# A change to a kernel

A Trainium2 kernel in raw Bass. Each change is traced through the code before it is run; then its result is given, and at the end why.

## The inputs

From the reference program:

~~~python
D_MODEL = 1024
BATCH = 1
SEQ = 256
DEPTH = 2
HEAD_DIM = 64
N_HEADS_A = 8
N_HEADS_B = 8
WIDTH_AB = (N_HEADS_A + N_HEADS_B) * HEAD_DIM
IN_AB = 3 * WIDTH_AB + N_HEADS_B
DILATED_CONFIGS = ((128, 1), (512, 4), (2048, 16))
ROPE_THETA = 500000.0
ROPE_DIM = HEAD_DIM // 4
BLOCK = 128
HGRN_EXPAND = 128
N_HEADS_C = D_MODEL // HGRN_EXPAND
HGRN_DK = HGRN_EXPAND
HGRN_DV = D_MODEL // N_HEADS_C
HGRN_CHUNK = 64
D_FF = 2816
N_EXPERTS = 8
TOP_K = 2
D_FF_EXPERT = 3584
N_EVEN = (DEPTH + 1) // 2
N_ODD = DEPTH // 2
EPS = 1e-6
kernel_name = "hybrid_dilated_fox_hgrn2_moe"
_drawn_inputs = setup_inputs
def setup_inputs(seed: int = 0) -> dict:
    key = jax.random.key(seed)
    ks = jax.random.split(key, 20)
    def w(k, shape, fan_in):
        return jax.random.normal(k, shape, jnp.float32) * fan_in ** -0.5
    def gain(k, shape):
        return 1.0 + 0.02 * jax.random.normal(k, shape, jnp.float32)
    x = jax.random.normal(ks[0], (BATCH, SEQ, D_MODEL), jnp.float32)
    offsets = jax.random.randint(ks[1], (BATCH, 1), 0, 4096, dtype=jnp.int32)
    positions = offsets + jnp.arange(SEQ, dtype=jnp.int32)[None, :]
    return {
        "x": x,
        "positions": positions,
        "norm_mix": gain(ks[2], (DEPTH, D_MODEL)),
        "norm_ffn": gain(ks[3], (DEPTH, D_MODEL)),
        "w_in_ab": w(ks[4], (N_EVEN, D_MODEL, IN_AB), D_MODEL),
        "fgate_bias": 3.0 + 0.5 * jax.random.normal(ks[5], (N_EVEN, N_HEADS_B), jnp.float32),
        "w_out_ab": w(ks[6], (N_EVEN, WIDTH_AB, D_MODEL), WIDTH_AB),
        "w_in_c": w(ks[7], (N_ODD, D_MODEL, 4 * D_MODEL), D_MODEL),
        "lower_bounds": 0.1 * jax.random.normal(ks[8], (DEPTH, D_MODEL), jnp.float32),
        "gnorm_c": gain(ks[9], (N_ODD, HGRN_DV)),
        "w_out_c": w(ks[10], (N_ODD, D_MODEL, D_MODEL), D_MODEL),
        "w_gate_ffn": w(ks[11], (N_EVEN, D_MODEL, D_FF), D_MODEL),
        "w_up_ffn": w(ks[12], (N_EVEN, D_MODEL, D_FF), D_MODEL),
        "w_down_ffn": w(ks[13], (N_EVEN, D_FF, D_MODEL), D_FF),
        "router": w(ks[14], (N_ODD, D_MODEL, N_EXPERTS), D_MODEL),
        "w_gate_moe": w(ks[15], (N_ODD, N_EXPERTS, D_MODEL, D_FF_EXPERT), D_MODEL),
        "w_up_moe": w(ks[16], (N_ODD, N_EXPERTS, D_MODEL, D_FF_EXPERT), D_MODEL),
        "w_down_moe": w(ks[17], (N_ODD, N_EXPERTS, D_FF_EXPERT, D_MODEL), D_FF_EXPERT),
        "norm_final": gain(ks[18], (D_MODEL,)),
    }
def setup_inputs(seed=0):
    import zlib
    import numpy as np
    out = dict(_drawn_inputs(seed))
    spreads = {}
    factors = {}
    for name, (base, spread) in spreads.items():
        noise = np.random.default_rng([zlib.crc32(name.encode()), seed]).standard_normal(out[name].shape)
        drawn = base * np.exp(spread * noise) if base else spread * noise
        out[name] = __import__('jax').numpy.asarray(drawn.astype(out[name].dtype))
    for name, factor in factors.items():
        out[name] = (out[name] * factor).astype(out[name].dtype)
    return out
~~~

## The kernel

This version passes the check below. Parts that the changes do not touch are left out, as marked.

~~~python
from contextlib import ExitStack
import numpy as np
import concourse.bass as bass
from concourse import mybir
ALU = mybir.AluOpType
ACT = mybir.ActivationFunctionType
F32 = mybir.dt.float32
F32R = mybir.dt.float32r
I32 = mybir.dt.int32
U32 = mybir.dt.uint32
AX_X = mybir.AxisListType.X
P = 128
SEQ = 256
T = SEQ // P
D = 1024
KD = D // P
HD = 64
NHA = 8
NHB = 8
# ... lines 20 to 26 left out
NE = 8
FFE = 3584
EPS = 1e-6
# ... lines 30 to 36 left out
C_ID, C_PERM, C_MA, C_MB, C_RST, C_FREQ, C_TRI, C_ONE, C_SLOT, C_IOTA, C_END = np.cumsum(
# ... lines 38 to 41 left out
    half = ROPE_DIM // 2
# ... lines 43 to 82 left out
def trunk(nc, x, positions, norm_mix, norm_ffn, w_in_ab, fgate_bias, w_out_ab, w_in_c, lower_bounds,
# ... lines 84 to 104 left out
    turn = [0]
    def enqueue_pair(name, c, w):
        for half in range(2):
# ... lines 108 to 114 stand in the diff
        enqueue_pair("oab", c, w_oab)
    sa, sb_, sd = (turn[0] % SPLIT, (turn[0] + 1) % SPLIT, (turn[0] + 2) % SPLIT)
    def enqueue_ff(kind, g):
# ... lines 118 to 143 left out
    with ExitStack() as ctx:
        def sb(name, shape, dt=F32):
            return ctx.enter_context(nc.sbuf_tensor(name, shape, dt))
        sems = {}
        def sem(name):
            if name not in sems:
                sems[name] = ctx.enter_context(nc.semaphore(name))
            return sems[name]
        consts = sb("consts", [P, C_END])
# ... lines 153 to 165 stand in the diff
        overflow = sb("overflow", [P, 2], I32)
        X = sb("X", [P, T, D])
        XN = sb("XN", [P, T, D])
        raw = sb("raw", [P, RAW, CHUNK_F])
# ... lines 170 to 172 left out
        with ExitStack() as before:
            def sb1(name, shape, dt=F32):
                return before.enter_context(nc.sbuf_tensor(name, shape, dt))
            A = [sb1(f"A{i}", [P, 2048]) for i in range(5)]
            arena = sb1("arena", [P, 3072])
            hbuf = sb1("hbuf", [P, 2, T * 256])
            gate_rows = sb1("gate_rows", [P, SEQ], F32R)
        hi_lo_e = sb("hi_lo_e", [P, SPLIT, 2, CHUNK_F], F32R)
# ... lines 181 to 186 stand in the diff
        onehot = A[1][0:NHB, 0:2048].rearrange("p (h q) -> p h q", h=NHB)
        gate_cols = hT[:, :, :, :].rearrange("p a b q -> p (a b q)").rearrange("p (h q) -> p h q", h=NHB)
        rope = arena[:, 0:6 * SEQ].rearrange("p (a q) -> p a q", a=6)
        fox = arena[0:NHB, 6 * SEQ:12 * SEQ].rearrange("p (a q) -> p a q", a=6)
# ... lines 191 to 198 left out
        gain = {"mix0": 0, "mix1": KD, "ffn0": 2 * KD, "ffn1": 3 * KD}
        NORMS = ["mix0", "ffn0", "mix1", "ffn1", "final"]
        SS, MS, RS = 0, 2, 4
        MX, SM, RI = 8, 40, 72
# ... lines 203 to 207 left out
        RAW_ROT = {"qa": hbuf[:, :, :].rearrange("p a (j q) -> p (a j) q", q=SEQ), "ka": K["a"]}
# ... lines 209 to 217 left out
        def bank_full(i):
            return sem(f"bank_full{i}")
        def bank_free(i):
            return sem(f"bank_free{i}")
        def evacuated(eng, key):
            b, use = work.where[key]
            eng.wait_ge(bank_free(b), use)
        def product(eng, key):
            b, use = work.where[key]
            eng.wait_ge(bank_full(b), use)
            return psum[b], b
        def product_of(key):
            b, use = work.where[key]
            return bank_full(b), use
# ... lines 232 to 234 left out
        def split_high(act, key):
# ... lines 236 to 239 left out
            nc.scalar.activation(parts_of(key)[0], raw[:, n % RAW, :], ACT.Copy).then_inc(sem("split_hi"), 1)
        def split_low(dve, key):
            n = position[key]
            dve.wait_ge(sem("split_hi"), n + 1)
            nc.vector.tensor_tensor(parts_of(key)[1], raw[:, n % RAW, :], parts_of(key)[0].bitcast(F32),
                                    ALU.subtract).then_inc(sem("split_lo"), 1)
# ... lines 246 to 284 left out
        PASS_START = [(0, 0, 0), (1, 0, 1), (0, 1, 2), (1, 1, 3), (2, 0, 4)]
# ... lines 286 to 296 left out
        VC = A[3][:, :].rearrange("p (t n) -> p t n", t=T)
        SG = A[4][:, :].rearrange("p (t n) -> p t n", t=T)
        LV = arena[:, 0:2048].rearrange("p (b h q) -> p b h q", b=2, h=4)
        DL = arena[:, 2048:3072].rearrange("p (h q) -> p h q", h=4)
# ... lines 301 to 308 left out
        def _(pe):
            def claim(key, turns=work):
                b, use = turns.take(key)
                if use > 1:
                    pe.wait_ge(bank_free(b), use - 1)
                return psum[b], b
            def transposed(src, name, ready):
                pe.wait_ge(*ready)
                for j in range(KD // 2):
                    ps, b = claim((name, j))
                    for kk in range(2):
                        for t in range(T):
                            k = 2 * j + kk
                            last = nc.tensor.transpose(ps[:, 256 * kk + P * t:256 * kk + P * t + P],
                                                       src[:, t, P * k:P * k + P], ident)
                    last.then_inc(bank_full(b), 1)
                for j in range(KD // 2):
                    evacuated(pe, (name, j))
# ... lines 327 to 339 left out
            def project_T_steps(name, c, out_name, turns=work):
                banks = [claim((out_name, j), turns) for j in range(2)]
                for half in range(2):
                    key = (name, c, half)
                    w = [v.rearrange("p (k n) -> p k n", k=4) for v in split(key)]
                    for j in range(4):
# ... lines 346 to 349 left out
                        if half:
                            if j % 2:
                                last.then_inc(bank_full(banks[j // 2][1]), 1)
# ... lines 353 to 364 left out
            def project_steps(name, c, out_name, turns=work):
                banks = [claim((out_name, t), turns) for t in range(T)]
                for half in range(2):
                    key = (name, c, half)
                    for t, last in enumerate(token_product(key, half, [b[0][:, :] for b in banks], 0, 0)):
                        if half:
                            last.then_inc(bank_full(banks[t][1]), 1)
# ... lines 372 to 394 left out
            pe.wait_ge(sem("consts_in"), 16)
            pe.wait_ge(sem("vecs_in"), 16 * 3)
            ps, b = claim("vecs")
# ... lines 398 to 410 stand in the diff
            for n, name in enumerate(("qa", "ka")):
                for jj in range(2):
                    evacuated(pe, (name, jj))
                    ps, b = claim(("rot", name, jj))
                    nc.tensor.matmul(ps[:, :], perm, RAW_ROT[name][:, 2 * jj:2 * jj + 2, :],
                                     start=True, stop=True).then_inc(bank_full(b), 1)
            def scores(h):
# ... lines 418 to 435 left out
                last.then_inc(bank_full(b), 1)
            def probs_T(h):
# ... lines 438 to 442 left out
                last.then_inc(bank_full(b), 1)
            def values(h):
# ... lines 445 to 457 left out
                last.then_inc(bank_full(b) if h % 2 else sem("even_values"), 1)
            def later_projections():
                yield from project_T_steps("ab", 3, "qb", beside)
                yield from project_T_steps("ab", 4, "kb", beside)
                yield from project_steps("ab", 5, "vb", beside)
# ... lines 463 to 479 left out
            transposed(XN, "ffn0", (sem("xn_ready"), 4))
            pe.wait_ge(sem("acc_free"), 4)
            for g in range(FG + 1):
# ... lines 483 to 487 left out
                if g > 0:
# ... lines 489 to 495 left out
                    last.then_inc(bank_full(b), 1)
                if g < FG:
                    for t, last in enumerate(token_product(("ff", g, 1), 1, [b[0][:, :] for b in banks], 0, 0)):
                        last.then_inc(bank_full(banks[t][1]), 1)
# ... lines 500 to 509 left out
                                             i == f == 0, i == FG - 1 and f == 1)
                    last.then_inc(sem("down_used"), 1)
                    done_at[("ff", i, 2)] = (sem("down_used"), i + 1)
            transposed(XN, "mix1", (sem("xn_ready"), 6))
# ... lines 514 to 520 stand in the diff
                for n in range(len(LEVELS) + 2):
                    if n == 0:
                        for jj in range(2):
                            evacuated(pe, (f"q{half}", jj))
# ... lines 525 to 528 left out
                    for g in range(1 if n == 1 else 2):
# ... lines 530 to 537 left out
                        last.then_inc(bank_full(b), 1)
# ... lines 539 to 545 left out
                for t in range(T):
                    ps, b = claim(("hgrn_o", half, t), side)
                    for i in range(4):
                        o = ps[:, P * i:P * i + P]
                        h = 4 * half + i
                        if t == 0:
                            last = nc.tensor.matmul(o, AT[:, i, 0, :], VC[:, 0, P * h:P * h + P], start=True, stop=True)
                        else:
                            nc.tensor.matmul(o, AX_[:, i, :], VC[:, 0, P * h:P * h + P], start=True, stop=False)
                            last = nc.tensor.matmul(o, AT[:, i, 1, :], VC[:, 1, P * h:P * h + P], start=False, stop=True)
# ... lines 556 to 571 stand in the diff
            tri, ones = consts[:, C_TRI:C_TRI + P], consts[:, C_ONE:C_ONE + P]
            chosen = [route[:, t, 56:64] for t in range(T)]
            nc.tensor.matmul(ps[:, 0:NE], tri, chosen[0], start=True, stop=True)
            nc.tensor.matmul(ps[:, NE:2 * NE], tri, chosen[1], start=True, stop=False)
            nc.tensor.matmul(ps[:, NE:2 * NE], ones, chosen[0], start=False, stop=True)
            nc.tensor.matmul(ps[:, 2 * NE:3 * NE], ones, chosen[0], start=True, stop=False)
            nc.tensor.matmul(ps[:, 2 * NE:3 * NE], ones, chosen[1], start=False, stop=True).then_inc(bank_full(b), 1)
            def gather(nxt, banks):
# ... lines 580 to 588 left out
                for t in range(T):
                    last = nc.tensor.transpose(ps[:, P * t:P * t + P], sel[:, t, :], ident)
                yield ("selT",), last
                ps = banks(("gate",))
                for t in range(T):
# ... lines 594 to 599 stand in the diff
            for key in (("x", 0), ("x", 1), ("selT",), ("gate",)):
                evacuated(pe, ("first",) + key)
            pe.wait_ge(sem("acc_free"), 12)
            def item(i, par, last_item):
# ... lines 604 to 660 left out
        def _(sp):
            sp.dma_start(X[:, :, :], x[0].rearrange("(t p) n -> p t n", p=P)).then_inc(sem("x_in"), 16)
# ... lines 663 to 692 left out
            for t in range(T):
                sp.wait_ge(sem("out_ready"), t + 1)
                sp.dma_start(out[0, P * t:P * t + P, :], XN[:, t, :]).then_inc(sem("out_done"), 16)
            sp.wait_ge(sem("out_done"), 16 * T)
        @block.gpsimd
        def _(pool):
            for b in range(BANKS_E):
                pool.sem_inc(sem(f"expert_free{b}"), 1)
            nc.gpsimd.memset(A[0][:, :], 0.0).then_inc(sem("queries_cleared"), 1)
# ... lines 702 to 704 left out
            nc.gpsimd.memset(A[1][:, :], 0.0).then_inc(sem("queries_cleared"), 1)
            pool.wait_ge(sem("gnorm_in"), 16)
            for c in range(2):
                for t in range(T):
                    evacuated(pool, (f"g{c}", t))
                    sgv = SG[:, t, 512 * c:512 * c + 512].rearrange("p (h n) -> p h n", h=4)
                    nc.gpsimd.tensor_tensor(sgv, sgv, gnorm[:, :].unsqueeze(1).to_broadcast([P, 4, P]),
                                            ALU.mult).then_inc(sem("gate_ready"), 1)
        @block.scalar
        def _(act):
            act.dma_start(consts[:, :], c_float).then_inc(sem("consts_in"), 16)
# ... lines 716 to 726 stand in the diff
                act.wait_ge(*x_ready)
                for t in range(T):
                    nc.scalar.activation(XN[:, t, :], X[:, t, :], ACT.Square,
                                         accum_out=small[:, SS + t:SS + t + 1]).then_inc(sem("squares"), 1)
                act.wait_ge(sem("ms_ready"), n + 1)
                nc.scalar.activation(small[:, MS:MS + 2], small[:, MS:MS + 2], ACT.Sqrt).then_inc(sem("rms_ready"), 1)
                act.wait_ge(sem("rs_ready"), n + 1)
                nc.scalar.activation(XN[:, 1, :], X[:, 1, :], ACT.Copy, scale=small[:, RS + 1:RS + 2])\
                    .then_inc(sem("xn_ready"), 1)
            def evacuate_T(name, g):
                for j in range(KD // 2):
                    ps, b = product(act, (name, j))
                    if g is None:
                        nc.scalar.activation(HTH[:, 2 * j:2 * j + 2, :], ps[:, :].rearrange("p (u q) -> p u q", u=2),
                                             ACT.Copy).then_inc(sem("xt_high"), 1)
                    else:
                        for kk in range(2):
                            k = 2 * j + kk
                            last = nc.scalar.activation(HTH[:, k, :], ps[:, 256 * kk:256 * kk + 256], ACT.Copy,
                                                        scale=vec_cols[:, g + k:g + k + 1])
# ... lines 747 to 762 stand in the diff
                    nc.scalar.activation(dst[:, 2 * j:2 * j + 2, :], ps[:, :].rearrange("p (u q) -> p u q", u=2), func,
                                         scale=scale).then_inc(bank_free(b), 1)
            high("ab", 1, 1)
# ... lines 766 to 773 left out
            nc.scalar.activation(fox[:, 3, :], fox[:, 3, :], ACT.Exp, scale=-1.0).then_inc(sem("fox_exp"), 1)
# ... lines 775 to 780 left out
            for j in range(2):
# ... lines 782 to 784 left out
                nc.scalar.activation(Q["b"][HD:P, 2 * j:2 * j + 2, 1, :], both[HD:P], ACT.Copy, scale=HD ** -0.5)\
                    .then_inc(bank_free(b), 1)
# ... lines 787 to 793 left out
            def head_pair_out(pair):
                ps, b = product(act, ("o", pair))
                if pair < len(PARKED):
                    nc.scalar.activation(PARKED[pair], ps[:, 0:SEQ], ACT.Copy).then_inc(bank_free(b), 1)
                    return
                if pair == len(PARKED):
                    act.wait_ge(*done_at[("ab", 5, 1)])
                    for early in range(pair):
                        evacuated(act, ("o", early))
                        nc.scalar.activation(HTH[:, early, :], PARKED[early], ACT.Copy).then_inc(sem("out_high"), 1)
                nc.scalar.activation(HTH[:, pair, :], ps[:, 0:SEQ], ACT.Copy).then_inc(sem("out_high"), 1)
            for i in range(NH + 5):
                if i < NH:
                    h = i
                    act.wait_ge(sem("max_ready"), h + 1)
                    for t in range(T):
                        s_ = S[h % SRING][:, P * t:P * t + P * (t + 1)]
                        nc.scalar.activation(s_, s_, ACT.Exp, bias=small[:, MX + 2 * h + t:MX + 2 * h + t + 1],
                                             accum_out=small[:, SM + 2 * h + t:SM + 2 * h + t + 1])\
# ... lines 813 to 815 left out
                if 2 <= i < NH + 2:
                    h = i - 2
                    if h >= 3:
                        if h % 2:
                            act.wait_ge(sem("even_values"), (h - 3) // 2 + 1)
                        else:
                            act.wait_ge(*product_of(("o", (h - 3) // 2)))
                    ps, b = product(act, ("p", h))
# ... lines 824 to 829 stand in the diff
            norm(1, (sem("acc_free"), 4))
            evacuate_T("ffn0", gain["ffn0"])
            for g in range(FG + 1):
                if g > 0:
                    ps, b = product(act, ("ht", g - 1))
                    nc.scalar.activation(hT[:, (g - 1) % 2, 0, :], ps[:, :], ACT.Copy).then_inc(sem("hT_high"), 1)
# ... lines 836 to 850 left out
            norm(2, (sem("acc_free"), 8))
            act.wait_ge(sem("lb_max"), 1)
            nc.scalar.activation(small[:, LBC:LBC + 16], small[:, LBC:LBC + 16], ACT.Exp).then_inc(sem("lb_exp"), 1)
# ... lines 854 to 868 left out
            def gates(c):
                for t in range(T):
                    ps, b = product(act, (f"g{c}", t))
                    nc.scalar.activation(SG[:, t, 512 * c:512 * c + 512], ps[:, :], ACT.Silu).then_inc(bank_free(b), 1)
            def beside_level(step):
                chunk = {2: (C_ORDER[5], 1), 4: (C_ORDER[6], 0), 6: (C_ORDER[6], 1), 8: (C_ORDER[7], 0), 10: (C_ORDER[7], 1)}
                if step in chunk:
# ... lines 876 to 883 stand in the diff
                    if n >= 3:
                        act.wait_ge(*done_at[("level", half, n - 2)])
                    elif half == 1:
                        act.wait_ge(*done_at[("level", 0, NLV - (1 if (NLV - n) % 2 else 0))])
                    for r in range(2):
                        width = P if n == 1 else LEVELS[n - 2]
                        dst, src = (v.rearrange("p h (m side z) -> p (h m) side z", side=2, z=width)[:, :, r, :]
                                    for v in (LV[:, n % 2], DL))
# ... lines 892 to 902 stand in the diff
                act.wait_ge(full(slot), arrived)
                act.wait_ge(*free_wait)
                nc.scalar.activation(e_split(kind, g)[0], raw[:, slot, :], ACT.Copy).then_inc(sem("split_hi"), 1)
# ... lines 906 to 908 left out
            def pass_start(p, which):
                for kind, g, n in which:
                    slot, arrived = raw_place(n, NE * p)
                    if p == 0 and g == 0:
                        wait = done_at[("oc", (kind + 1) // 2, (kind + 1) % 2)]
                    elif p == 0:
                        wait = (sem("acc_full"), 8)
                    elif kind == 0:
                        wait = (sem("expert_half_used"), GE * NE * p + g - 1)
                    elif kind == 1:
                        wait = e_full(("gu", GE - 2 + g), NE * p - 1)
                    else:
# ... lines 921 to 928 stand in the diff
                for h in range(2):
                    ps = wait(("x", h))
                    nc.scalar.activation(XE[:, par, 0, 4 * h:4 * h + 4, :], ps[:, :].rearrange("p (k q) -> p k q", k=4),
                                         ACT.Copy).then_inc(sem("xe_high"), 1)
# ... lines 933 to 935 left out
            place_x(0, lambda key: product(act, ("first",) + key)[0]).then_inc(bank_free(b), 1)
            pass_start(0, PASS_START[2:])
            def item(i, par, last):
# ... lines 939 to 941 left out
                def split_step(g, which):
                    for (kind, gg, n), (_, _, n0) in zip(item_splits(i, g, last), item_splits(0, g, last)):
                        if kind not in which:
                            continue
                        slot, arrived = raw_place(n0, i)
# ... lines 947 to 954 left out
                        high_e(kind, gg, slot, None, arrived, wait)
# ... lines 956 to 968 left out
                for c in range(2):
                    nc.scalar.activation(ye[:, 512 * c:512 * c + 512], ybank[c][:, :], ACT.Copy,
                                         scale=slot_gate[:, par:par + 1]).then_inc(sem("ye_ready"), 1)
# ... lines 972 to 981 left out
            norm(4, (sem("x_final"), 1))
        @block.vector
        def _(dve):
            count = [0]
            def link(ins):
                count[0] += 1
                ins.then_inc(sem("dve_chain"), 1)
                dve.wait_ge(sem("dve_chain"), count[0])
            def norm(n):
                dve.wait_ge(sem("squares"), 2 * n + 2)
                nc.vector.tensor_scalar(small[:, MS:MS + 2], small[:, SS:SS + 2], 1.0 / D, EPS, ALU.mult, ALU.add)\
                    .then_inc(sem("ms_ready"), 1)
                dve.wait_ge(sem("rms_ready"), n + 1)
                nc.vector.reciprocal(small[:, RS:RS + 2], small[:, MS:MS + 2]).then_inc(sem("rs_ready"), 1)
                dve.wait_ge(sem("rs_ready"), n + 1)
                nc.vector.tensor_scalar(XN[:, 0, :], X[:, 0, :], small[:, RS:RS + 1], None, ALU.mult)\
                    .then_inc(sem("xn_ready"), 1)
            highs = [0]
            def evacuate_T(name, g):
                for j in range(KD // 2):
                    b, _ = work.where[(name, j)]
                    ps = psum[b]
                    highs[0] += 1
                    dve.wait_ge(sem("xt_high"), highs[0])
                    if g is None:
                        last = nc.vector.tensor_tensor(HTL[:, 2 * j:2 * j + 2, :], ps[:, :].rearrange("p (u q) -> p u q", u=2),
                                                       HTH[:, 2 * j:2 * j + 2, :].bitcast(F32), ALU.subtract)
                    else:
                        for kk in range(2):
                            k = 2 * j + kk
                            last = nc.vector.scalar_tensor_tensor(HTL[:, k, :], ps[:, 256 * kk:256 * kk + 256],
                                                                  vec_cols[:, g + k:g + k + 1], HTH[:, k, :].bitcast(F32),
                                                                  ALU.mult, ALU.subtract)
                    last.then_inc(bank_free(b), 1)
            def low(*key):
                split_low(dve, key)
            def residual(wait, already):
                for n in range(4):
                    c, t = divmod(n, 2)
# ... lines 1021 to 1026 stand in the diff
            C3 = float(two_pi - C1 - C2)
            ROUND = 12582912.0
            PI_IN = float(np.nextafter(np.float32(np.pi), np.float32(0)))
            dve.wait_ge(sem("pos_in"), 16)
# ... lines 1031 to 1035 left out
            for part in (C1, C2, C3):
                link(nc.vector.scalar_tensor_tensor(rope[:, 4, :], rope[:, 5, :], -part, rope[:, 4, :], ALU.mult, ALU.add))
            link(nc.vector.tensor_scalar(rope[:, 3, :], rope[:, 4, :], PI_IN, -PI_IN, ALU.min, ALU.max))
            link(nc.vector.tensor_scalar(rope[:, 2, :], rope[:, 4, :], np.pi / 2, None, ALU.add))
            link(nc.vector.tensor_scalar(rope[:, 5, :], rope[:, 2, :], np.pi, -two_pi, ALU.is_gt, ALU.mult))
# ... lines 1041 to 1054 stand in the diff
            evacuated(dve, "flogit")
            nc.vector.scalar_tensor_tensor(fox[:, 3, :], fox[:, 2, :], -1.0, fox[:, 2, :], ALU.mult, ALU.max)\
                .then_inc(sem("fox_abs"), 1)
            link(nc.vector.tensor_scalar(fox[:, 2, :], fox[:, 2, :], 0.0, None, ALU.min))
            link(nc.vector.memset(fox[:, 4, :], 1.0))
            def rotate(name, n):
                for jj in range(2):
                    ps, b = product(dve, ("rot", name, jj))
                    raw_ = RAW_ROT[name][:, 2 * jj:2 * jj + 2, :]
# ... lines 1064 to 1067 left out
                    nc.vector.tensor_tensor(rt, ps[:, :].rearrange("p (u q) -> p u q", u=2),
                                            sinT.unsqueeze(1).to_broadcast([P, 2, SEQ]), ALU.mult).then_inc(bank_free(b), 1)
# ... lines 1070 to 1080 left out
            def copy_tokens(name, dst, c0):
                for t in range(T):
                    ps, b = product(dve, (name, t))
                    nc.vector.tensor_copy(dst[:, t, c0:c0 + 512], ps[:, :]).then_inc(bank_free(b), 1)
# ... lines 1085 to 1114 left out
            for i in range(NH + 5):
                if i < NH:
                    h = i
                    if h >= SRING:
                        dve.wait_ge(bank_full(work.where[("p", h - SRING)][0]), work.where[("p", h - SRING)][1])
# ... lines 1120 to 1126 left out
                    last.then_inc(bank_free(b), 1)
                    evacuated(dve, ("s", h))
                    nc.vector.tensor_scalar(small[:, MX + 2 * h:MX + 2 * h + 2], small[:, MX + 2 * h:MX + 2 * h + 2],
                                            -1.0, None, ALU.mult).then_inc(sem("max_ready"), 1)
# ... lines 1131 to 1138 left out
                if i >= 5 + 2 * len(PARKED) and i % 2 == 1:
# ... lines 1140 to 1144 left out
                    dve.wait_ge(sem("out_high"), pair + 1)
                    nc.vector.tensor_tensor(HTL[:, pair, :], psum[b][:, 0:SEQ], HTH[:, pair, :].bitcast(F32),
                                            ALU.subtract).then_inc(bank_free(b), 1)
# ... lines 1148 to 1153 stand in the diff
            low("ff", 0, 1)
            norm(1)
            evacuate_T("ffn0", gain["ffn0"])
            for g in range(FG + 1):
                if g > 0:
                    b, _ = work.where[("ht", g - 1)]
                    dve.wait_ge(sem("hT_high"), g)
                    nc.vector.tensor_tensor(hT[:, (g - 1) % 2, 1, :], psum[b][:, :],
                                            hT[:, (g - 1) % 2, 0, :].bitcast(F32), ALU.subtract).then_inc(bank_free(b), 1)
# ... lines 1163 to 1166 left out
                if g < FG:
                    for t in range(T):
# ... lines 1169 to 1171 left out
                        nc.vector.tensor_tensor(ht_, ht_, psum[b][:, 256:512], ALU.mult).then_inc(bank_free(b), 1)
# ... lines 1173 to 1183 left out
            nc.vector.tensor_tensor(oml, l0, small[:, 120:128], ALU.subtract).then_inc(sem("lb_max"), 1)
# ... lines 1185 to 1201 left out
            nc.vector.tensor_scalar(KC[:, :, :], BC[:, :, :], -1.0, 1.0, ALU.mult, ALU.add).then_inc(sem("kc_ready"), 1)
# ... lines 1203 to 1243 left out
            def beside_level(step):
                chunk = {2: (C_ORDER[5], 1), 4: (C_ORDER[6], 0), 6: (C_ORDER[6], 1), 8: (C_ORDER[7], 0), 10: (C_ORDER[7], 1)}
                if step in chunk:
# ... lines 1247 to 1254 stand in the diff
                    nc.vector.tensor_copy(AX_, ps[:, :].rearrange("p (h q) -> p h q", h=4)).then_inc(bank_free(b), 1)
                    return
                for g in range(2):
# ... lines 1258 to 1260 left out
                    if n == 0:
                        last = nc.vector.tensor_tensor(dst, pv, consts[:, C_ID:C_ID + P].unsqueeze(1)
                                                       .to_broadcast([P, 4, P]), ALU.mult)
                    else:
                        last = nc.vector.copy_predicated(dst, level_mask[:, n - 2, :].unsqueeze(1)
# ... lines 1266 to 1271 stand in the diff
                    evacuated(dve, (f"q{half}", jj))
                if half == 1:
                    beside_level(NLV + 1)
# ... lines 1275 to 1277 left out
                for n in range(1, NLV + 1):
                    dve.wait_ge(sem("decay_ready"), half * NLV + n)
                    if n < NLV:
                        delta(half, n + 1)
# ... lines 1282 to 1302 stand in the diff
            def low_e(kind, g, slot, value):
                dve.wait_ge(sem("split_hi"), value)
                high_, low_ = e_split(kind, g)
                nc.vector.tensor_tensor(low_, raw[:, slot, :], high_.bitcast(F32), ALU.subtract).then_inc(sem("split_lo"), 1)
            def pass_start(p, which):
# ... lines 1308 to 1319 stand in the diff
            for t in range(T):
                link(nc.vector.max(route[:, t, 8:16], route[:, t, 0:NE]))
                link(nc.vector.max_index(route[:, t, 16:24].bitcast(U32), route[:, t, 8:16], route[:, t, 0:NE]))
# ... lines 1323 to 1348 left out
            nc.vector.reduce_max(small[:, 120:121], ps[:, 2 * NE:3 * NE], AX_X).then_inc(bank_free(b), 1)
# ... lines 1350 to 1360 left out
            def place_x(par, nxt, wait, bank, freed):
                for h in range(2):
                    dve.wait_ge(sem("xe_high"), nxt * 2 + (h + 1))
                    ps = bank(("x", h))
                    nc.vector.tensor_tensor(XE[:, par, 1, 4 * h:4 * h + 4, :], ps[:, :].rearrange("p (k q) -> p k q", k=4),
                                            XE[:, par, 0, 4 * h:4 * h + 4, :].bitcast(F32), ALU.subtract).then_inc(freed(("x", h)), 1)
# ... lines 1367 to 1373 left out
            def item(i, par, last):
# ... lines 1375 to 1397 left out
                for n in range(4):
# ... lines 1399 to 1401 left out
                    nc.vector.tensor_tensor(xs, xs, bank(("y", n))[:, :], ALU.add).then_inc(e_read(("y", n), i)[0], 1)
# ... lines 1403 to 1415 left out
            dve.wait_ge(sem("xn_ready"), 10)
            dve.wait_ge(sem("final_in"), 16)
            for t in range(T):
                nc.vector.tensor_tensor(XN[:, t, :], XN[:, t, :], gain_row[:, :], ALU.mult).then_inc(sem("out_ready"), 1)
# ... lines 1420 to 1438 left out
~~~

## The check

Each version is built for the chip and then run in the instruction-level simulator with its race detector on. The run must end, and the outputs must be finite and agree with the reference within bounds. A version can fail by a data race, a semaphore race, a deadlock, NaN or inf, wrong values, a read of memory that it has not written, or a refusal by the build. The simulator fills memory that was never written with NaN and refuses most reads of bytes that still belong to an earlier tile.

## Change 1, to the kernel above

~~~diff
--- before.py
+++ after.py
@@ -108,7 +108,7 @@
             enqueue((name, c, half), turn[0] % SPLIT, plain_parts(w, half, 512 * c))
             turn[0] += 1
     w_ab, w_oab, w_c, w_oc = w_in_ab[0], w_out_ab[0], w_in_c[0], w_out_c[0]
-    C_ORDER = (2, 3, 0, 1, 4, 5, 6, 7)
+    C_ORDER = (2, 3, 0, 1, 4, 6, 5, 7)
     for c in range(6):
         enqueue_pair("ab", c, w_ab)
     for c in range(2):
@@ -153,13 +153,13 @@
         level_mask = sb("level_mask", [P, len(LEVELS), P], mybir.dt.uint8)
         vec_rows = sb("vec_rows", [6 * KD, P])
         vec_cols = sb("vec_cols", [P, 6 * KD])
-        wf = sb("wf", [P, KD, NHB])
-        wr = sb("wr", [P, KD, NE])
+        narrow = sb("narrow", [P, 2, KD, NE], F32R)
         fbias = sb("fbias", [NHB, 1])
         gnorm = sb("gnorm", [P, P])
         gain_row = sb("gain_row", [P, D])
         small = sb("small", [P, 128])
         route = sb("route", [P, T, 64])
+        wf, wr = (route[:, t, :].rearrange("p (k n) -> p k n", n=NE) for t in range(T))
         rank_of = sb("rank_of", [P, T, 2 * NE + 1])
         combine = sb("combine", [P, T, 2 * NE + 1])
         slot_gate = sb("slot_gate", [P, 2])
@@ -181,6 +181,7 @@
         sel = sb("sel", [P, T, P])
         selT = sb("selT", [P, 2, T * P])
         ye = sb("ye", [P, D])
+        logits = sel[0:NE, :, :].rearrange("p t q -> p (t q)")
         hexp = sb("hexp", [P, 2, 256])
         HTH, HTL = (xt[:, 2048 * m:2048 * m + 2048].rearrange("p (k q) -> p k q", k=KD) for m in range(2))
         XE = xt[:, :].rearrange("p (par m k q) -> p par m k q", par=2, m=2, k=KD)
@@ -398,13 +399,17 @@
             nc.tensor.transpose(ps[:, 0:6 * KD], vec_rows[:, :], consts[0:6 * KD, C_ID:C_ID + 6 * KD])\
                 .then_inc(bank_full(b), 1)
             transposed(XN, "mix0", (sem("xn_ready"), 2))
-            pe.wait_ge(sem("wf_in"), 16)
-            ps, b = claim("flogit")
-            for k in range(KD):
-                for m, v in enumerate((HTH, HTL)):
-                    last = nc.tensor.matmul(ps[0:NHB, 0:SEQ], wf[:, k, :], v[:, k, :].bitcast(F32),
-                                            start=(k == m == 0), stop=(k == KD - 1 and m == 1))
-            last.then_inc(bank_full(b), 1)
+            def narrow_product(key, use):
+                pe.wait_ge(sem("narrow_low"), use)
+                ps, b = claim(key)
+                for k in range(KD):
+                    for m in range(2):
+                        for v in (HTH, HTL):
+                            last = nc.tensor.matmul(ps[0:NE, 0:SEQ], narrow[:, m, k, :], v[:, k, :],
+                                                    start=(k == m == 0 and v is HTH),
+                                                    stop=(k == KD - 1 and m == 1 and v is HTL))
+                last.then_inc(bank_full(b), 1)
+            narrow_product("flogit", 1)
             project_T("ab", 0, "qa")
             project_T("ab", 1, "ka")
             project("ab", 2, "va")
@@ -514,7 +519,7 @@
             for c, name in ((2, "f0"), (3, "f1"), (0, "q0"), (1, "q1")):
                 project_T("c", c, name)
             def c_pieces():
-                for c, name in ((4, "v0"), (5, "v1"), (6, "g0"), (7, "g1")):
+                for c, name in ((4, "v0"), (6, "g0"), (5, "v1"), (7, "g1")):
                     yield from project_steps("c", c, name, beside)
             pieces = c_pieces()
             for half in range(2):
@@ -556,16 +561,14 @@
                     last.then_inc(bank_full(b), 1)
                 done_at[("at", half)] = filled(b)
             assert next(pieces, "done") == "done"
-            transposed(XN, "hgrn_out", (sem("hgrn_ready"), 1))
+            transposed(XN, "hgrn_out", (sem("hgrn_ready"), 2))
             out_project("oc", 8, 4)
-            transposed(XN, "ffn1", (sem("xg_ready"), 1))
-            pe.wait_ge(sem("wr_in"), 16)
+            transposed(XN, "ffn1", (sem("xn_ready"), 8))
+            narrow_product("router_T", 2)
+            evacuated(pe, "router_T")
             ps, b = claim("router")
             for t in range(T):
-                for k in range(KD):
-                    for m, v in enumerate((HTH, HTL)):
-                        last = nc.tensor.matmul(ps[:, NE * t:NE * t + NE], v[:, k, P * t:P * t + P].bitcast(F32), wr[:, k, :],
-                                                start=(k == m == 0), stop=(k == KD - 1 and m == 1))
+                last = nc.tensor.transpose(ps[:, NE * t:NE * t + NE], logits[:, P * t:P * t + P], consts[0:NE, C_ID:C_ID + NE])
             last.then_inc(bank_full(b), 1)
             pe.wait_ge(sem("chosen_ready"), 1)
             ps, b = claim("rank")
@@ -594,6 +597,7 @@
                     last = nc.tensor.matmul(ps[:, 0:1], sel[:, t, :], combine[:, t, bass.ds(nxt, 1)],
                                             start=(t == 0), stop=(t == T - 1))
                 yield ("gate",), last
+            pe.wait_ge(sem("xg_ready"), 1)
             pe.wait_ge(sem("sel_ready"), 1)
             for key, last in gather(0, lambda key: claim(("first",) + key)[0]):
                 last.then_inc(bank_full(work.where[("first",) + key][0]), 1)
@@ -716,11 +720,11 @@
             act.dma_start(vec_rows[0:2 * KD, :], norm_mix.rearrange("l (k p) -> (l k) p", p=P)).then_inc(sem("vecs_in"), 16)
             act.dma_start(vec_rows[2 * KD:4 * KD, :], norm_ffn.rearrange("l (k p) -> (l k) p", p=P)).then_inc(sem("vecs_in"), 16)
             act.dma_start(vec_rows[4 * KD:6 * KD, :], lower_bounds.rearrange("l (k p) -> (l k) p", p=P)).then_inc(sem("vecs_in"), 16)
-            act.dma_start(wf[:, :, :], w_ab[:, 3072:3072 + NHB].rearrange("(k p) n -> p k n", p=P)).then_inc(sem("wf_in"), 16)
+            act.dma_start(wf, w_ab[:, 3072:3072 + NHB].rearrange("(k p) n -> p k n", p=P)).then_inc(sem("wf_in"), 16)
             act.dma_start(pos_i[:, :], positions[0:1, :].partition_broadcast(P)).then_inc(sem("pos_in"), 16)
             act.dma_start(fbias[:, :], fgate_bias[0:1, :].rearrange("a h -> h a")).then_inc(sem("fox_in"), 16)
             act.dma_start(onehot, c_onehot).then_inc(sem("onehot_in"), 16)
-            act.dma_start(wr[:, :, :], router[0].rearrange("(k p) n -> p k n", p=P)).then_inc(sem("wr_in"), 16)
+            act.dma_start(wr, router[0].rearrange("(k p) n -> p k n", p=P)).then_inc(sem("wr_in"), 16)
             act.dma_start(gnorm[:, :], gnorm_c[0:1, :].partition_broadcast(P)).then_inc(sem("gnorm_in"), 16)
             act.dma_start(gain_row[:, :], norm_ffn[1:2, :].partition_broadcast(P)).then_inc(sem("gain_row_in"), 16)
             def norm(n, x_ready):
@@ -747,16 +751,20 @@
                         last.then_inc(sem("xt_high"), 1)
             def high(*key):
                 split_high(act, key)
+            norm(0, (sem("x_in"), 16))
+            def narrow_high(raw_, arrived):
+                act.wait_ge(arrived, 16)
+                nc.scalar.activation(narrow[:, 0, :, :], raw_, ACT.Copy).then_inc(sem("narrow_high"), 1)
+            narrow_high(wf, sem("wf_in"))
+            high("ab", 0, 0)
+            evacuated(act, "vecs")
+            evacuate_T("mix0", gain["mix0"])
+            high("ab", 0, 1)
+            high("ab", 1, 0)
             act.wait_ge(sem("onehot_in"), 16)
             act.wait_ge(sem("gates_cleared"), 2)
             for row in (0, 32):
                 nc.scalar.activation(gate_cols[row:row + NHB], onehot, ACT.Copy).then_inc(sem("onehot_placed"), 1)
-            high("ab", 0, 0)
-            high("ab", 0, 1)
-            high("ab", 1, 0)
-            norm(0, (sem("x_in"), 16))
-            evacuated(act, "vecs")
-            evacuate_T("mix0", gain["mix0"])
             def copy_T(name, dst, scale, func=ACT.Copy):
                 for j in range(2):
                     ps, b = product(act, (name, j))
@@ -824,6 +832,8 @@
                     nc.scalar.activation(PT[h % 3], ps[:, 0:3 * P], ACT.Copy).then_inc(bank_free(b), 1)
                 beside_head(i)
             act.dma_start(level_words, c_level).then_inc(sem("level_in"), 16)
+            act.wait_ge(*product_of("flogit"))
+            narrow_high(wr, sem("wr_in"))
             high("oab", 1, 1)
             high("ff", 0, 0)
             high("ff", 0, 1)
@@ -876,8 +886,12 @@
                     high("c", *chunk[step])
                 if step in (12, 14, 16):
                     high("oc", *((0, 0), (0, 1), (1, 0))[(step - 12) // 2])
-                if step in (12, 16):
-                    gates((step - 12) // 4)
+                if step in (8, 16):
+                    gates(step // 16)
+            def head_roots(half):
+                head_ms = small[:, MX + 8 * half:MX + 8 * half + 8]
+                act.wait_ge(sem("head_ms"), half + 1)
+                nc.scalar.activation(head_ms, head_ms, ACT.Sqrt).then_inc(sem("head_rms"), 1)
             for half in range(2):
                 for n in range(1, NLV + 1):
                     act.wait_ge(sem("delta_ready"), half * NLV + n)
@@ -892,11 +906,12 @@
                         last = nc.scalar.activation(dst, src, ACT.Exp, scale=(-1.0, 1.0)[r])
                     last.then_inc(sem("decay_ready"), 1)
                     beside_level(half * (NLV + 1) + n)
+                if half == 1:
+                    head_roots(0)
                 for t in range(T):
                     ps, b = product(act, ("hgrn_o", half, t))
                     nc.scalar.activation(XN[:, t, 512 * half:512 * half + 512], ps[:, :], ACT.Copy).then_inc(bank_free(b), 1)
-            act.wait_ge(sem("head_ms"), 1)
-            nc.scalar.activation(small[:, MX:MX + 16], small[:, MX:MX + 16], ACT.Sqrt).then_inc(sem("head_rms"), 1)
+            head_roots(1)
             evacuate_T("hgrn_out", None)
             high("oc", 1, 1)
             def high_e(kind, g, slot, value, arrived, free_wait):
@@ -921,8 +936,9 @@
                         wait = (sem("expert_down_used"), GE * NE * p + g - 1)
                     high_e(kind, g, slot, None, arrived, wait)
             norm(3, (sem("acc_free"), 12))
-            pass_start(0, PASS_START[0:2])
-            evacuate_T("ffn1", None)
+            pass_start(0, PASS_START[0:1])
+            evacuate_T("ffn1", gain["ffn1"])
+            pass_start(0, PASS_START[1:2])
             act.wait_ge(sem("top_gap"), 1)
             nc.scalar.activation(route[:, :, 32:33], route[:, :, 32:33], ACT.Exp).then_inc(sem("gap_exp"), 1)
             def place_x(par, wait):
@@ -1021,6 +1037,19 @@
                     dve.wait_ge(wait[0], wait[1] + (n + 1 if already is None else 0))
                     xs = X[:, t, 512 * c:512 * c + 512]
                     nc.vector.tensor_tensor(xs, xs, acc[2 * t + c][:, :], ALU.add).then_inc(sem("acc_free"), 1)
+            ps, b = product(dve, "vecs")
+            nc.vector.tensor_copy(vec_cols[:, :], ps[:, 0:6 * KD]).then_inc(bank_free(b), 1)
+            norm(0)
+            def narrow_low(raw_, use):
+                dve.wait_ge(sem("narrow_high"), use)
+                nc.vector.tensor_tensor(narrow[:, 1, :, :], raw_, narrow[:, 0, :, :].bitcast(F32),
+                                        ALU.subtract).then_inc(sem("narrow_low"), 1)
+            narrow_low(wf, 1)
+            low("ab", 0, 0)
+            evacuated(dve, "vecs")
+            evacuate_T("mix0", gain["mix0"])
+            low("ab", 0, 1)
+            low("ab", 1, 0)
             two_pi = 2.0 * np.pi
             C1 = 6.28125
             C2 = float(np.float32(two_pi - C1))
@@ -1041,14 +1070,6 @@
             link(nc.vector.tensor_tensor(rope[:, 2, :], rope[:, 2, :], rope[:, 5, :], ALU.add))
             nc.vector.tensor_scalar(rope[:, 2, :], rope[:, 2, :], PI_IN, -PI_IN, ALU.min, ALU.max)\
                 .then_inc(sem("angle_ready"), 1)
-            low("ab", 0, 0)
-            low("ab", 0, 1)
-            ps, b = product(dve, "vecs")
-            nc.vector.tensor_copy(vec_cols[:, :], ps[:, 0:6 * KD]).then_inc(bank_free(b), 1)
-            evacuated(dve, "vecs")
-            norm(0)
-            low("ab", 1, 0)
-            evacuate_T("mix0", gain["mix0"])
             dve.wait_ge(sem("fox_in"), 16)
             ps, b = product(dve, "flogit")
             nc.vector.tensor_scalar(fox[:, 2, :], ps[0:NHB, 0:SEQ], fbias[:, 0:1], None, ALU.add).then_inc(bank_free(b), 1)
@@ -1148,6 +1169,7 @@
                 beside_head(i)
             low("oab", 1, 1)
             low("ff", 0, 0)
+            narrow_low(wr, 2)
             dve.wait_ge(sem("level_in"), 16)
             nc.vector.tensor_copy(level_mask[:, :, :], level_words).then_inc(sem("level_masks"), 1)
             residual((sem("acc_full"), 0), None)
@@ -1247,8 +1269,8 @@
                     low("c", *chunk[step])
                 if step in (12, 14, 16):
                     low("oc", *((0, 0), (0, 1), (1, 0))[(step - 12) // 2])
-                if step in (4, 8):
-                    copy_tokens(f"v{step // 8}", VC, 512 * (step // 8))
+                if step in (4, 12):
+                    copy_tokens(f"v{step // 12}", VC, 512 * (step // 12))
             def select(half, n):
                 if n == 1:
                     ps, b = product(dve, ("lv", half, 1, 0))
@@ -1266,6 +1288,31 @@
                                                          .to_broadcast([P, 4, P]), pv)
                     last.then_inc(bank_free(b), 1)
                 evacuated(dve, ("lv", half, n, 1))
+            def head_of(half, t, i):
+                return XN[:, t, 512 * half + P * i:512 * half + P * i + P]
+            def head_squares(half):
+                for t in range(T):
+                    evacuated(dve, ("hgrn_o", half, t))
+                    for i in range(4):
+                        o = head_of(half, t, i)
+                        last = nc.vector.tensor_tensor_reduce(
+                            out=DL[:, i, P * t:P * t + P], in0=o, in1=o, scale=1.0, scalar=0.0,
+                            op0=ALU.mult, op1=ALU.add, accum_out=small[:, MX + 8 * half + 4 * t + i:MX + 8 * half + 4 * t + i + 1])
+                link(last)
+                hm = small[:, MX + 8 * half:MX + 8 * half + 8]
+                nc.vector.tensor_scalar(hm, hm, 1.0 / P, EPS, ALU.mult, ALU.add).then_inc(sem("head_ms"), 1)
+            def head_scale(half):
+                dve.wait_ge(sem("head_rms"), half + 1)
+                hm = small[:, MX + 8 * half:MX + 8 * half + 8]
+                link(nc.vector.reciprocal(hm, hm))
+                dve.wait_ge(sem("gate_ready"), 2 * half + 2)
+                for t in range(T):
+                    for i in range(4):
+                        last = nc.vector.scalar_tensor_tensor(
+                            head_of(half, t, i), head_of(half, t, i),
+                            small[:, MX + 8 * half + 4 * t + i:MX + 8 * half + 4 * t + i + 1],
+                            SG[:, t, 512 * half + P * i:512 * half + P * i + P], ALU.mult, ALU.mult)
+                last.then_inc(sem("hgrn_ready"), 1)
             dve.wait_ge(sem("level_masks"), 1)
             for half in range(2):
                 for jj in range(2):
@@ -1282,21 +1329,12 @@
                     scale_operands(half, n)
                     select(half, n - 1)
                     beside_level(half * (NLV + 1) + n)
+                if half == 1:
+                    head_squares(0)
+                    head_scale(0)
                 select(half, NLV)
-            for half in range(2):
-                for t in range(T):
-                    evacuated(dve, ("hgrn_o", half, t))
-            heads = XN[:, :, :].rearrange("p t (h n) -> p (t h) n", n=P)
-            sq = A[0][:, :].rearrange("p (g n) -> p g n", n=P)
-            link(nc.vector.tensor_tensor(sq, heads, heads, ALU.mult))
-            hm = small[:, MX:MX + 16]
-            link(nc.vector.tensor_reduce(hm, sq, AX_X, ALU.add))
-            nc.vector.tensor_scalar(hm, hm, 1.0 / P, EPS, ALU.mult, ALU.add).then_inc(sem("head_ms"), 1)
-            dve.wait_ge(sem("head_rms"), 1)
-            link(nc.vector.reciprocal(hm, hm))
-            link(nc.vector.tensor_tensor(heads, heads, hm.unsqueeze(2).to_broadcast([P, 16, P]), ALU.mult))
-            dve.wait_ge(sem("gate_ready"), 4)
-            nc.vector.tensor_tensor(XN[:, :, :], XN[:, :, :], SG, ALU.mult).then_inc(sem("hgrn_ready"), 1)
+            head_squares(1)
+            head_scale(1)
             evacuate_T("hgrn_out", None)
             low("oc", 1, 1)
             residual((sem("acc_full"), 4), None)
@@ -1308,12 +1346,16 @@
                 for kind, g, n in which:
                     low_e(kind, g, (N0 + n) % RAW, p * NE * PER_ITEM + N0 + n + 1)
             norm(3)
+            pass_start(0, PASS_START[0:1])
+            evacuate_T("ffn1", gain["ffn1"])
             dve.wait_ge(sem("gain_row_in"), 16)
             dve.wait_ge(sem("xn_ready"), 8)
+            dve.wait_ge(*product_of(("ffn1", KD // 2 - 1)))
             nc.vector.tensor_tensor(XN[:, :, :], XN[:, :, :], gain_row[:, :].unsqueeze(1).to_broadcast([P, T, D]),
                                     ALU.mult).then_inc(sem("xg_ready"), 1)
-            pass_start(0, PASS_START[0:2])
-            evacuate_T("ffn1", None)
+            pass_start(0, PASS_START[1:2])
+            ps, b = product(dve, "router_T")
+            nc.vector.tensor_copy(logits, ps[0:NE, 0:SEQ]).then_inc(bank_free(b), 1)
             ps, b = product(dve, "router")
             nc.vector.tensor_copy(route[:, :, 0:NE], ps[:, 0:2 * NE].rearrange("p (t e) -> p t e", t=T)).then_inc(bank_free(b), 1)
             evacuated(dve, "router")
~~~

### Trace

1. Hunks in order.
 - `C_ORDER` swaps chunks 5 and 6.
 - `wf`/`wr` become views of `route[:, t, :]`; new F32R `narrow`; `logits` is a view of `sel`.
 - PE: `narrow_product` serves `flogit` and the new `router_T`; pieces run v0, g0, v1, g1; `hgrn_ready` is awaited at 2; `ffn1` transposes wait `xn_ready` 8; `xg_ready` is awaited before the gather.
 - ACT: DMA destinations; `norm(0)` and the mix0 evacuation first, `onehot` copies later; `narrow_high` twice; gates at steps 8 and 16; two `head_roots`; `PASS_START[1:2]` after the ffn1 evacuation.
 - DVE: the mix0 work goes ahead of the rope work; `narrow_low` twice; v1 copied at step 12; per-half squares and scaling; gain multiply after the transposes; logits copy.

2. `C_ORDER`. Entries 5, 6, 7 are now 6, 5, 7. The split table gives (6,1) at step 2, (5,0) and (5,1) at 4 and 6, (7,0) and (7,1) at 8 and 10, on both ACT and DVE. `c_pieces` consumes 4, 6, 5, 7, the same sequence, so split turns and consumption agree.

3. Could the `beside` bank ring lock? Previously evacuations were v0 at DVE 4, v1 at DVE 8, g0 at ACT 12, g1 at ACT 16. Now they are v0 at DVE 4, g0 at ACT 8, v1 at DVE 12, g1 at ACT 16. The second piece drains in ACT's `beside_level(8)`, which follows the decay of that step, and `high("c", 7, 0)` precedes the gates. The step numbers per piece are unchanged, so each next claim finds its drain at the same step.

4. v1 lands in half 1. `hgrn_o` for half 0 reads `VC[:, 0, P * h:P * h + P]` with h = 0 to 3, columns 0 to 511, which is v0 only. h = 4 to 7 needs v1. PE's wait on the v copies lies in omitted lines, so whether it names one half or both cannot be read; the printed lines show no cycle.

5. Storage of `wf` and `wr`. `route` is [128, 2, 64]; KD*NE = 64 fills each half exactly, so the two DMAs are disjoint. The first printed later write is `route[:, :, 0:NE]` after the product of `router`. PE reached `router` after `narrow_low` 2, whose DVE instruction read `wr` and itself waited for ACT's read. The overwrite is ordered. Space: 2*8*8*4 = 512 bytes for `narrow` replaces 256 + 256.

6. `narrow` reuse. First trip: `act.wait_ge(arrived, 16)`, ACT writes part 0 (`narrow_high` 1), DVE writes part 1 (`narrow_low` 1), PE multiplies. Second trip: ACT waits `product_of("flogit")`, incremented by the last of 32 matmuls. The Trainium skill's TensorE page says matmuls complete in program order, so all reads are over. DVE waits `narrow_high` 2, hence follows too. The old `wf_in` and `wr_in` waits on PE are replaced by `narrow_low`, with ACT holding the DMA waits.

7. Shapes: stationary [128, 8], moving [128, 256], output `ps[0:8, 0:256]`. Both operands are F32R, since `HTH` was bitcast to F32 before. `start` holds only at k = m = 0 with `HTH`; `stop` only at k = 7, m = 1, `HTL`. High and low parts of both operands are summed, so precision is kept.

8. Start-up order. DVE first takes `vecs`; PE makes it after `consts_in` and 48 on `vecs_in`, all DMAs that ACT issues before `norm(0)`. ACT squares X, DVE answers `ms_ready`, ACT roots, DVE reciprocates. Then ACT `narrow_high`, `high ab 0 0`; DVE `narrow_low`, `low ab 0 0`; both evacuate mix0. Does `vec_cols` have its guard? `evacuated(act, "vecs")` and `evacuated(dve, "vecs")` both precede use. Split order remains 00, 01, 10 on both engines. The moved `onehot` copies keep their two waits, and `onehot_placed` still reaches 2.

9. `head_squares(0)` writes `DL`, which ACT reads for decays. It runs after DVE passed `decay_ready` = 2*NLV in the n = NLV trip, and ACT's increment follows its last `DL` read. The later `head_squares(1)` rewrites the same slices on DVE, after the `link(last)` of `head_squares(0)`, which waits for the earlier writes. Indices: i to 3, P*t to 128, inside [4, 256].

10. Statistics. Accumulators sit at 8 + 8*half + 4*t + i, columns 8 to 23. `link(last)` separates the eight accumulators from the `tensor_scalar`; DVE is a strict FIFO, so the last completion covers the others. `head_ms` 1 releases `head_roots(0)`, `head_rms` 1 releases the reciprocal, `link` orders the scale reads.

11. Is there a cycle in half 1? ACT finishes its levels, then waits `head_ms` 1; DVE emits this after the levels and before `select(half, NLV)`. DVE needs `hgrn_o` half 0 evacuated, which ACT did before half 1, and `gate_ready` 2, which the pool emits after g0. ACT answers `head_rms`, DVE selects, PE makes half 1, ACT copies, DVE squares. No edge points back. `hgrn_ready` receives one increment per half, so 2 means both; gate c = half matches columns 512*half.

12. ffn1. `transposed` waits `xn_ready` 8, four norms times two. Gain is now applied from `vec_cols` column 3*KD, which holds `norm_ffn` row 1, the same row as `gain_row`. The in-place multiply of XN could overtake the transposes; `dve.wait_ge(*product_of(("ffn1", KD // 2 - 1)))` closes that, as it is the last transpose. The gather waits `xg_ready` 1.

13. Order there: ACT splits pass 0, evacuates, splits pass 1; DVE mirrors it with the multiply between. PE waits `narrow_low` 2, then `evacuated(pe, "router_T")`, given by DVE after its second pass split. On ACT pass 1 waits on the arrival of its raw slot, `full(slot)`, and on an earlier `oc` product. `split_hi` order stays 0, 1, then the rest, so nothing blocks.

14. `logits` uses 8 partitions of `sel`, written by `tensor_copy` from PSUM. Its bytes may overlap the closed `before` buffers; DVE reaches this after PE's `router_T`, behind both `hgrn_ready` increments. The transposes take [8, 128] with an 8x8 identity into `ps[:, 8t:8t+8]`, matching the old layout, and the copy is finished before PE reads it. `sel` proper is printed as read only after `sel_ready`, following the rank product.

15. Weighing. No printed line leaves an access unordered, a count unmet or an operand illegal. The riskiest new access is the in-place gain multiply over XN while PE transposes it, closed by the `product_of(("ffn1", KD // 2 - 1))` wait. The open point is the unseen v wait of step 4. The forecast is a pass.

Verdict before the run: it passes the check (chance of passing: 80 in 100).

### Result

The version passed the check.

## Why change 1 passed

A near version deadlocked:

~~~text
DeadlockException: Deadlock detected!
simulate(): machine quiescent with 47 timeline(s) still parked — deadlock:
  core 0 I-11969: parked on SemWait { wait: SyncWait { sync_type: semaphore, id: 104, ant_name: Some("bank_full1"), wait_mode: sem_ge_imm, wait_value: Some(27), wait_reg: None }, receive_overhead_ns: 8 }
  core 0 I-14720: parked on SemWait { wait: SyncWait { sync_type: semaphore, id: 200, ant_name: Some("xe_high"), wait_mode: sem_ge_imm, wait_value: Some(2), wait_reg: None }, receive_overhead_ns: 7 }
[cut]
~~~

From that version to this one:

~~~diff
--- before.py
+++ after.py
@@ -566,5 +566,5 @@
             transposed(XN, "ffn1", (sem("xn_ready"), 8))
             narrow_product("router_T", 2)
-            pe.wait_ge(sem("logits_copied"), 1)
+            evacuated(pe, "router_T")
             ps, b = claim("router")
             for t in range(T):
@@ -1356,5 +1356,5 @@
             pass_start(0, PASS_START[1:2])
             ps, b = product(dve, "router_T")
-            nc.vector.tensor_copy(logits, ps[0:NE, 0:SEQ]).then_inc(sem("logits_copied"), 1)
+            nc.vector.tensor_copy(logits, ps[0:NE, 0:SEQ]).then_inc(bank_free(b), 1)
             ps, b = product(dve, "router")
             nc.vector.tensor_copy(route[:, :, 0:NE], ps[:, 0:2 * NE].rearrange("p (t e) -> p t e", t=T)).then_inc(bank_free(b), 1)
~~~

The place where the near version broke was the bank that `router_T` borrows. `narrow_product` calls `claim(key)` from the `work` ring, and a later claim of that bank executes `pe.wait_ge(bank_free(b), use - 1)`. Each use must therefore be paid back once. Here `nc.vector.tensor_copy(logits, ps[0:NE, 0:SEQ]).then_inc(bank_free(b), 1)` pays it, and `evacuated(pe, "router_T")` uses the same count to hold PE's transposes until `logits` is written.

The near version differs only there: the copy incremented `logits_copied`, which satisfied PE's read of `logits` but left `bank_free` of that bank one short for good. PE then parks at the next claim of that bank.

The message fits. A wait on `xe_high` at 2 is `place_x` on DVE with `nxt` 0 and `h` 1, so the first `x` block went through and the second did not. The wait on `bank_full1` at 27 is likely ACT in `place_x`, awaiting the second block. PE's own wait is cut; likely it is `bank_free1` at 26, in the claim for `("first", "x", 1)`. That claim is the fourth after `router_T` (`router`, `rank`, first `x`, second `x`), so a ring of four banks would fit; its size is not printed.

The deciding rule, one `bank_free` per claim, comes from the code.

The trace in hindsight. Step 13 came nearest: it notes that `evacuated(pe, "router_T")` is "given by DVE after its second pass split", so PE's wait has a source. It does not go on to say that the same increment returns the bank to the ring, which is what the near version lost; step 15 ranked the in-place gain multiply as riskier instead. Recounted: 32 matmuls, `xn_ready` 8, column 3*KD and accumulator columns 8 to 23 all hold. Step 4 rested on left-out lines for PE's v wait and for the `LEVELS` length behind "v1 lands in half 1". Step 14's overlap of `sel` with the closed `before` buffers also rests on left-out lines. The pass shows only that neither causes a fault in the simulator; no chip run is shown.

To carry over. When a change adds a claim from a counted ring of PSUM banks, check that its consumer increments that bank's free semaphore exactly once. A separate semaphore that only orders the copied data leaves a later claim of the bank waiting for ever.
